# A change to a kernel

A Trainium2 kernel in raw Bass. Each change is traced through the code before it is run; then its result is given, and at the end why.

## The inputs

From the reference program:

~~~python
D_MODEL = 1024
BATCH = 1
SEQ = 512
DEPTH = 1
MIX_WIDTH = D_MODEL
HGRN_WIDTH = MIX_WIDTH // 2
HGRN_HEADS = 4
HGRN_HEAD_DIM = HGRN_WIDTH // HGRN_HEADS
CONV_WIDTH = MIX_WIDTH - HGRN_WIDTH
CONV_GROUPS = 8
CONV_K = 3
FFN_CONV_K = 3
D_FF = 2816
CHUNK = 64
EPS = 1e-6
IN_COLS = 4 * HGRN_WIDTH + 3 * CONV_WIDTH
DEPTH_2 = 2
N_A_LAYERS = DEPTH_2 // 2
N_B_LAYERS = DEPTH_2 - N_A_LAYERS
POOL_WINDOWS = (2, 4, 8, 16)
N_POOL_GROUPS = len(POOL_WINDOWS)
POOL_GROUP = D_MODEL // N_POOL_GROUPS
N_HEADS = 16
QK_NOPE_DIM = 128
QK_ROPE_DIM = 64
QK_DIM = QK_NOPE_DIM + QK_ROPE_DIM
V_DIM = 128
Q_LORA_RANK = 256
KV_LORA_RANK = 128
ROPE_THETA = 10000.0
Q_BLOCK = 128
RMS_EPS = 1e-6
_drawn_inputs = setup_inputs
def setup_inputs(seed=0):
    out = dict(first_inputs(seed))
    for name, value in second_inputs(seed + 1).items():
        if name != "x":
            out[name + "_2"] = value
    return out
def setup_inputs(seed=0):
    import zlib
    import numpy as np
    out = dict(_drawn_inputs(seed))
    spreads = {}
    factors = {'ffn_pre_norm_2': 8.0,
     'mix_norm_2': 6.092,
     'ffn_post_norm_2': 8.0,
     'pool_scale_2': 5.784,
     'kv_in_norm_2': 8.0,
     'ckv_norm_2': 22.654,
     'q_lora_norm_2': 8.0,
     'final_norm_2': 8.042}
    for name, (base, spread) in spreads.items():
        noise = np.random.default_rng([zlib.crc32(name.encode()), seed]).standard_normal(out[name].shape)
        drawn = base * np.exp(spread * noise) if base else spread * noise
        out[name] = __import__('jax').numpy.asarray(drawn.astype(out[name].dtype))
    for name, factor in factors.items():
        out[name] = (out[name] * factor).astype(out[name].dtype)
    return out
~~~

## The kernel

This version passes the check below. Parts that the changes do not touch are left out, as marked.

~~~python
from contextlib import ExitStack
import concourse.bass as bass
from concourse import mybir
F32 = mybir.dt.float32
F32R = mybir.dt.float32r
BF16 = mybir.dt.bfloat16
U8 = mybir.dt.uint8
ACT = mybir.ActivationFunctionType
ALU = mybir.AluOpType
AX_X = mybir.AxisListType.X
P = 128
T = 512
# ... lines 13 to 15 left out
FT = FF // P
TC = T // P
UC = 256
UNIT = DT * UC
# ... lines 20 to 23 left out
QR = 2
EPS = 1e-6
RING = 4
LOG_EXP = "natural_log_exp_and_others"
LEVELS = [1, 2, 4, 8, 16, 32, 64]
QUARTERS = 4
# ... lines 30 to 44 left out
UB, GB = {}, {}
_u = _g = 0
for _name, _nu, _ng in PHASES:
    UB[_name], GB[_name] = _u, _g
# ... lines 49 to 56 left out
CHUNKS = [2, 3, 3, 3]
# ... lines 58 to 60 left out
HT = T // 2
# ... lines 62 to 94 left out
def build(nc, A, out):
    ctx = ExitStack()
    with ctx:
        def sb(name, shape, dt=F32, where=ctx):
            return where.enter_context(nc.sbuf_tensor(name, shape, dt))
        def sem(name):
            return ctx.enter_context(nc.semaphore(name))
        xT = sb("xT", [P, DT * T])
        raw = sb("raw", [P, 2 * UNIT])
        whi = sb("whi", [P, 2 * UNIT], F32R)
        wlo = sb("wlo", [P, 2 * UNIT], F32R)
        R = sb("R", [P, T])
        acc = sb("acc", [P, T])
        sq = sb("sq", [P, 2 * T])
        work = sb("work", [P, 6 * T])
        Tt, At, Ut = (work[:, 2 * j * T:2 * (j + 1) * T] for j in range(3))
# ... lines 111 to 123 left out
        rowsum = sb("rowsum", [P, 8])
# ... lines 125 to 205 left out
        KN = sb("KN", [P, 4 * T], F32, at)
        QN = sb("QN", [P, 4 * T], F32, at)
        VV = sb("VV", [P, TC * 512], F32, at)
        QRt = sb("QRt", [P, 2 * T], F32, at)
        Prb = sb("Prb", [P, 10 * P], F32, at)
        rope_q = sb("rope_q", [P, 2 * T], F32, at)
        ckhi = sb("ckhi", [P, T], F32R, at)
        cklo = sb("cklo", [P, T], F32R, at)
        cqhi = sb("cqhi", [P, QR * T], F32R, at)
        cqlo = sb("cqlo", [P, QR * T], F32R, at)
# ... lines 216 to 223 stand in the diff
        ring, stat, misc = banks[:RING], banks[4], banks[5]
        bank_x, bank_y, bank_d = ([banks[b] for b in pair] for pair in ((0, 3), (1, 5), (2, 6)))
        plain_banks = [[banks[0:2], banks[2:4]], [banks[5:7], [banks[7], banks[4]]]]
        first_down, later_down = (0, 1, 2, 3, 4, 5, 6, 7), (0, 1, 2, 7, 4, 3, 5, 6)
        U_BANKS = (0, 1, 2, 7), (3, 5, 6, 0)
        Z_BANKS = 4, 7, 5, 6
# ... lines 230 to 246 left out
        qrope_turned = sem("qrope_turned")
# ... lines 248 to 252 left out
        groups_done = sem("groups_done")
        evacuated = sem("evacuated")
# ... lines 255 to 275 left out
        small_root = sem("small_root")
# ... lines 277 to 309 left out
        mixed_ready = sem("mixed_ready")
        inv_loaded = sem("inv_loaded")
        small_step = sem("small_step")
# ... lines 313 to 323 stand in the diff
        exp_ready = sem("exp_ready")
        recip_ready = sem("recip_ready")
        probs_ready = sem("probs_ready")
# ... lines 327 to 331 left out
        outlo_ready = sem("outlo_ready")
# ... lines 333 to 363 left out
        def tile(t, k, n=T):
            return t[:, k * n:(k + 1) * n] if isinstance(k, int) else t[:, bass.ds(k * n, n)]
# ... lines 366 to 368 left out
        def slot(t, n, kt=DT, width=UC):
# ... lines 370 to 402 left out
        def _(sp):
# ... lines 404 to 420 left out
            for j, part in enumerate([1, 0, 5, 6, 4, 3, 2]):
# ... lines 422 to 425 left out
                if j == 0:
                    for name, n in VECTORS:
                        if COL[name]:
                            sp.dma_start(rows[COL[name]:COL[name] + n, 0:P], vector_rows(name)).then_inc(rows_loaded, 16)
                    taps = A["ffn_conv_w"].rearrange("a b (k p) -> (a b k) p", p=P)
                    sp.dma_start(rows[0:88, P:2 * P], taps[0:88]).then_inc(rows_loaded, 16)
                    sp.dma_start(rows[0:44, 2 * P:3 * P], taps[88:132]).then_inc(rows_loaded, 16)
                    for dst, name in ((wide_masks, "masks"), (wide_causal, "causal"), (perm, "perm")):
                        sp.dma_start(dst[:, :], A[name]).then_inc(consts_loaded, 16)
            def column_blocks(name, w, ksplit, unroll=False):
                nk = len(ksplit)
                for i in steps(sp, 2, unroll):
                    for b in range(2):
                        k0 = 0
                        for j, kt in enumerate(ksplit):
                            s = (b * nk + j) % 2
                            c0 = i * (2 * UC) + b * UC
                            src = w[:, k0:k0 + kt, c0:c0 + UC] if isinstance(c0, int) else \
# ... lines 444 to 456 left out
            def ffn(m, between=None):
# ... lines 458 to 460 left out
                for c, pairs in enumerate(CHUNKS):
                    kt = 2 * pairs
# ... lines 463 to 476 left out
            sp.wait_ge(m7_done, strassen_no(1, FT // 2 - 1, 1) + 1)
            sp.dma_start(inv[:, :], A["inv_count"].to_broadcast([P, 4 * 16])).then_inc(inv_loaded, 16)
# ... lines 479 to 484 left out
            def load_rope_kv():
                sp.wait_ge(down_done, group_no(3, 0, 0))
                sp.dma_start(rope_kv[:, :], A["rope"]).then_inc(rope_kv_loaded, 16)
# ... lines 488 to 494 left out
            r0, r1 = raw[:, 0:UNIT], raw[:, UNIT:UNIT + 512]
            def quarter_weights(q):
                def cols_of(t):
                    return t[:, q * 512:(q + 1) * 512] if isinstance(q, int) else t[:, bass.ds(q * 512, 512)]
                def heads(t, e0, e1):
                    return uq[:, t, q * 4:(q + 1) * 4, e0:e1] if isinstance(q, int) else \
                        uq[:, t, bass.ds(q * 4, 4), e0:e1]
                sp.wait_ge(wlo_ready[0], split_count(q * 2 + UB["attn"], 0) - 4)
                if not isinstance(q, int):
                    sp.wait_ge(keys_split, 1)
                sp.dma_start(r0[:, 0:512], cols_of(uk)).then_inc(part_loaded, 16)
                sp.dma_start(r0[:, 512:1024], cols_of(uv)).then_inc(part_loaded, 16)
                sp.dma_start(r0[:, 1024:1536].rearrange("p (h e) -> p h e", h=4),
                             heads(0, 0, NOPE)).then_inc(part_loaded, 16)
                sp.dma_start(r0[:, 1536:2048].rearrange("p (h e) -> p h e", h=4),
                             heads(1, 0, NOPE)).then_inc(raw_ready[0], 16)
                sp.wait_ge(wlo_ready[1], split_count(q * 2 + (UB["attn"] + 1), 1) - 4)
                sp.dma_start(r1[:, 0:256].rearrange("p (h e) -> p h e", h=4),
# ... lines 513 to 524 stand in the diff
            sp.dma_start(g_row[:, :], A["final_norm_2"].rearrange("(o d) -> o d", o=1).to_broadcast([P, D])
                         ).then_inc(g_row_loaded, 16)
            for c in range(TC):
                if c in (0, 2, 3):
                    sp.wait_ge(scaled_vec, (1, 0, 2, 3)[c])
                if c in (1, 3):
                    sp.wait_ge(scaled_act, (0, 1, 0, 2)[c])
                sp.dma_start(out[0, c * P:(c + 1) * P, :], ob[:, c * D:(c + 1) * D]).then_inc(stored, 16)
            sp.wait_ge(stored, 16 * TC)
        @block.gpsimd
        def _(pool):
            nc.gpsimd.memset(ones[:, :], 1.0).then_inc(ones_ready, 1)
            nc.gpsimd.memset(eps[:, :], EPS).then_inc(ones_ready, 1)
            def rope_lo(n):
                pool.wait_ge(whi_ready[1], split_count(n, 1))
                c = slice(UNIT, UNIT + 512)
                nc.gpsimd.tensor_tensor(wlo[:, c], raw[:, c], whi[:, c].bitcast(F32), ALU.subtract
                                        ).then_inc(wlo_ready[1], 4)
            def split_lo(n, s):
                pool.wait_ge(whi_ready[s], split_count(n, s))
                c = slice(s * UNIT, (s + 1) * UNIT)
                nc.gpsimd.tensor_tensor(wlo[:, c], raw[:, c], whi[:, c].bitcast(F32), ALU.subtract
                                        ).then_inc(wlo_ready[s], 4)
            def sum_squares(name, splits=()):
# ... lines 549 to 551 left out
                for k in range(1, ADDS[name] + 1):
# ... lines 553 to 558 left out
                    nc.gpsimd.tensor_tensor(acc[:, :], a0, tile(sq, k % 2), ALU.add).then_inc(acc_added, 1)
            def unit_sums(m, i, h):
# ... lines 561 to 567 left out
                nc.gpsimd.tensor_tensor(a21, a11, a21, ALU.subtract).then_inc(adds_done[h], 1)
                pool.wait_ge(adds_done[h], base + 1)
                nc.gpsimd.tensor_tensor(s2, s1, a11, ALU.subtract).then_inc(adds_done[h], 1)
                pool.wait_ge(adds_done[h], base + 3)
                nc.gpsimd.tensor_tensor(s4, a12, s2, ALU.subtract).then_inc(adds_done[h], 1)
            def ffn_sums(m):
                for pos in range(4):
                    n = 4 * (m - 1) + pos
                    t, last = t_sums[pos % 2], t_last[:, pos * HT:(pos + 1) * HT]
# ... lines 577 to 581 left out
                    nc.gpsimd.tensor_tensor(t.rearrange("p (o c) -> p o c", o=3)[:, 0::2, :], parts[:, 1::2, :],
                                            parts[:, 0:2, :], ALU.subtract).then_inc(tsum_added, 1)
                    pool.wait_ge(tsum_added, 3 * n + 1)
                    nc.gpsimd.tensor_tensor(t[:, HT:2 * HT], w[3], t[:, 0:HT], ALU.subtract).then_inc(tsum_added, 1)
                    pool.wait_ge(tsum_added, 3 * n + 2)
                    nc.gpsimd.tensor_tensor(last, w[2], t[:, HT:2 * HT], ALU.subtract).then_inc(tsum_added, 1)
# ... lines 588 to 597 left out
            for l, hs in enumerate(LEVELS):
# ... lines 599 to 603 left out
                nc.gpsimd.tensor_tensor(e[:, :, 0, :], ref, b[:, :, 0, :], ALU.subtract).then_inc(level_arg, 1)
                nc.gpsimd.tensor_tensor(e[:, :, 1, :], b[:, :, 1, :], ref, ALU.subtract).then_inc(level_arg, 1)
# ... lines 606 to 637 left out
        def _(a):
# ... lines 639 to 704 left out
            def root(name, dst=None, sums=None):
                j = NORM[name]
                dst, sums = R[:, :] if dst is None else dst, stat[:, :] if sums is None else sums
# ... lines 708 to 776 left out
            def project(name, ksplit, norm, unroll=False, t=xT, limit=UNITS, after=None, seam=False):
                nk = len(ksplit)
                nc.scalar.preload_act_table_set(LOG_EXP)
                for i in steps(a, 2, unroll):
                    for b in range(2):
# ... lines 782 to 793 left out
                        for f in range(2):
# ... lines 795 to 801 left out
                            if seam:
                                a.wait_ge(groups_done, k + (GB[name] + 1))
                                src = ring[gr][:, :]
                            else:
                                a.wait_ge(evacuated, k + (GB[name] + 1))
                                src = tile(t, k)
# ... lines 808 to 831 left out
            def up(m, norm=None, conv=False):
                name = f"up{m}"
                gb, hb = GB[name], FT * m
# ... lines 835 to 883 left out
            def fill_down(m, c, b):
# ... lines 885 to 890 left out
                dst = sxhi[b // 2][:, 0:w] if s else whi[:, (b // 2) * UNIT:(b // 2) * UNIT + w]
# ... lines 892 to 902 left out
            def keep(m, i, h, which):
                u = strassen_no(m, i, h)
                done, kept_, src, at_ = {
# ... lines 906 to 1026 left out
            for u in range(2):
                for c in (0, 2):
                    a.wait_ge(u_done, 4 * u + c + 1)
                    nc.scalar.activation(mixed_u[:, c * D + u * T:c * D + (u + 1) * T], banks[U_BANKS[u][c]][:, :],
                                         ACT.Copy, scale=rcol[:, c:c + 1]).then_inc(u_act, 1)
# ... lines 1032 to 1052 left out
            def keys_hi(n, q, c0, c1, more):
                a.wait_ge(raw_ready[0], (n - 0) * 8 + 16)
                a.wait_ge(part_loaded, q * 48 + 48)
                nc.scalar.activation(whi[:, c0:c1], raw[:, c0:c1], ACT.Copy).then_inc(whi_ready[0], more)
            def rope_hi(n, q, value):
                a.wait_ge(raw_ready[1], (n - 1) * 8 + 16)
                a.wait_ge(rope_part_loaded, q * 16 + 16)
                a.wait_ge(groups_done, value)
                c = slice(UNIT, UNIT + 512)
                nc.scalar.activation(whi[:, c], raw[:, c], ACT.Copy).then_inc(whi_ready[1], 4)
            def query_hi(j):
# ... lines 1064 to 1088 stand in the diff
                def exps(h, i0=0, i1=TC):
                    for i in range(i0, i1):
                        e = 4 * h + i
                        a.wait_ge(negmax_ready, q * 16 + (e + 1))
                        c = 4 * (h % 2) + i
                        off = i * (i + 1) // 2 * P
                        nc.scalar.activation(probs(h)[:, off:off + (i + 1) * P], ring[i][:, 0:(i + 1) * P],
                                             ACT.Exp, bias=negmax[:, c:c + 1], scale=float((NOPE + ROPE) ** -0.5),
                                             accum_out=rowsum[:, c:c + 1]).then_inc(exp_ready, 1)
                exps(0)
                for h in range(4):
                    if h < 3:
                        exps(h + 1, 0, TC - 1 if h < 2 else TC)
                    if h < 3:
                        a.wait_ge(turned_ready, q * 12 + (3 * h + 2))
                        nc.scalar.activation(PT[:, 4 * P:7 * P], banks[5][:, 0:3 * P], ACT.Copy
                                             ).then_inc(turned_act, 1)
                    else:
                        a.wait_ge(turned_ready, q * 12 + (3 * h + 1))
                        nc.scalar.activation(PT[:, 0:4 * P], banks[4][:, 0:4 * P], ACT.Copy).then_inc(turned_act, 1)
                    a.wait_ge(turned_ready, q * 12 + (3 * h + 3))
                    nc.scalar.activation(PT[:, 7 * P:10 * P], banks[6][:, 0:3 * P], ACT.Copy).then_inc(turned_act, 1)
# ... lines 1111 to 1113 left out
                    nc.scalar.activation(tile(oThi, q * 4 + h), banks[7][:, :], ACT.Copy).then_inc(outhi_ready, 1)
# ... lines 1115 to 1135 left out
            a.wait_ge(small_root, smalls[0])
            a.wait_ge(rows_taken, DT)
            for c, d in ((1, slice(D, 2 * D)), (3, slice(3 * D + D // 2, 4 * D))):
                nc.scalar.activation(ob[:, d], ob[:, d], ACT.Copy, scale=rcol[:, c:c + 1]).then_inc(scaled_act, 1)
        @block.tensor
        def _(pe):
            def unit_ready(n, s):
                pe.wait_ge(wlo_ready[s], split_count(n, s))
# ... lines 1144 to 1147 left out
            def three(bank, whi_, wlo_, xhi, xlo, first, last):
                nc.tensor.matmul(bank, wlo_, xhi, start=first, stop=False)
                nc.tensor.matmul(bank, whi_, xlo, start=False, stop=False)
                return nc.tensor.matmul(bank, whi_, xhi, start=False, stop=last)
# ... lines 1152 to 1203 left out
            def up_unit(n, s, g, xg, order=range(DT)):
                unit_ready(n, s)
                w, wl = slot(whi, s), slot(wlo, s)
                for f in range(2):
                    bank_free(g + f)
                    bank = ring[(2 * s + f) % RING][:, :]
# ... lines 1210 to 1378 left out
            def old_ffn(m, norm):
# ... lines 1380 to 1382 left out
                for f in range(2):
                    pe.wait_ge(wlo_ready[0], split_count(n, 0) - 2 + 2 * f)
                    bank_free(GB[name] + 4 + f)
                    for k in range(DT):
                        last = three(ring[f][:, :], slot(whi, 0)[:, k, f * P:(f + 1) * P],
# ... lines 1388 to 1494 left out
            def turn_rows(k):
                bank = banks[turn_banks[k]]
# ... lines 1497 to 1503 left out
            def last_down(group):
                kt = 2 * CHUNKS[3]
# ... lines 1506 to 1525 left out
            def down_chunk(m, c):
                kt = 2 * CHUNKS[c]
                last = PAIR0[c] + CHUNKS[c] - 1
                def group(g, ks):
                    b, f = g // 2, g % 2
                    n, s = down_no(m, c, b), b % 2
                    if ks[0] == 0:
                        pe.wait_ge(wlo_ready[s], split_count(n, s))
                        pe.wait_ge(out_taken, 2 * unit_no(m, last, int(g > 4)) + 2 if c else
                                   2 * unit_no(m, int(g > 3), int(g in (2, 3, 4, 7))) + 2)
                        if group_no(m, c, g) >= 8:
                            pe.wait_ge(down_taken, group_no(m, c, g) - 7)
                    o = (b // 2) * UNIT
                    for k in ks:
                        pe.wait_ge(pair_ready, pair_no(m, PAIR0[c] + k // 2) + 1)
                        at_ = slice(k * UC + f * P, k * UC + (f + 1) * P)
                        if s:
                            left, left_lo = sxhi[b // 2][:, at_], sxlo[b // 2][:, at_]
                        else:
                            left, left_lo = whi[:, o + at_.start:o + at_.stop], wlo[:, o + at_.start:o + at_.stop]
                        ins = three(banks[(later_down if c else first_down)[g]][:, :], left, left_lo, tile(chi, k), tile(clo, k),
                                    k == 0, k == kt - 1)
                    if ks[-1] == kt - 1:
                        ins.then_inc(down_done, 1)
# ... lines 1550 to 1573 left out
            for w in range(4):
# ... lines 1575 to 1579 left out
                for c in range(TC):
# ... lines 1581 to 1584 left out
                    bank = banks[U_BANKS[u][c]][:, half * UC:(half + 1) * UC]
# ... lines 1586 to 1601 left out
            for k in range(DT):
                w, bank = k // 2, banks[Z_BANKS[k % 4]]
# ... lines 1604 to 1621 left out
            def narrow(name, norm, counts, bank0):
                for u in range(2):
                    unit_ready(UB[name] + u, u)
                    bank_free(GB[name] + u)
                    w, wl = slot(whi, u, DT, P), slot(wlo, u, DT, P)
                    for k in range(DT):
                        pe.wait_ge(xg_ready, XG[name] + k + 1)
                        m = three(ring[bank0 + u][:, :], w[:, k, :], wl[:, k, :], tile(xghi_kv if name == "kv" else xghi, k),
# ... lines 1630 to 1635 left out
            def key_extras():
# ... lines 1637 to 1639 left out
                nc.tensor.matmul(banks[7][:, :], perm[:, :], Ut[:, T:2 * T], start=True, stop=True
                                 ).then_inc(key_turned, 1)
            ffn(3, one_by_one, key_extras, (3, 0, 1))
            narrow("dq", "mix1", (1, 3), 0)
# ... lines 1644 to 1664 stand in the diff
                    if n == 7:
                        pe.wait_ge(small_log, 7)
                        pe.wait_ge(outlo_ready, q * 4 + 1)
                    if n > 7:
                        pe.wait_ge(evacuated, q * 14 + (gb + n - 7))
                    return banks[n % 8][:, :]
                def queries(x, n):
                    bank = group(n)
                    for kt in range(QR):
                        o = 1024 + kt * 512 + x * P
# ... lines 1675 to 1689 stand in the diff
                    three(group(6 + x), ckhi[:, c], cklo[:, c], w0[0][:, 512:1024], w0[1][:, 512:1024],
                          True, True).then_inc(groups_done, 1)
                for x in range(4):
# ... lines 1693 to 1699 stand in the diff
                        if h == 0:
                            if i == 3:
                                pe.wait_ge(evacuated, q * 14 + (gb + 12))
                        else:
                            pe.wait_ge(exp_ready, q * 16 + (4 * (h - 1) + i + 1))
# ... lines 1705 to 1724 stand in the diff
                        scores(h + 1, 0, TC - 1 if h < 2 else TC)
                    if h == 0:
                        pe.wait_ge(evacuated, q * 14 + (gb + 14))
                    for i in range(TC):
                        pe.wait_ge(probs_ready, q * 16 + (4 * h + i + 1))
                        off = i * (i + 1) // 2
                        for j in range(i + 1):
                            bank, at_ = [(banks[4], i), (banks[5], i - 1), (banks[6], i - 2), (banks[6], 2)][j]
                            m = nc.tensor.transpose(bank[:, at_ * P:(at_ + 1) * P],
# ... lines 1734 to 1740 left out
                    pe.wait_ge(outlo_ready, q * 4 + (h + 1))
                    seg = 0
                    for j in range(TC):
                        if j == (1 if h == 3 else 0):
                            pe.wait_ge(turned_vec, q * 4 + (h + 1))
                        elif j < 3:
                            pe.wait_ge(turned_act, q * 8 + (2 * h + (2 if j == 2 else 1)))
                        n = (TC - j) * P
                        m = nc.tensor.matmul(banks[7][:, j * P:T], VV[:, j * 512 + h * P:j * 512 + (h + 1) * P],
# ... lines 1750 to 1755 stand in the diff
            project("w_o", [8, 8], oThi, oTlo, outlo_ready, 1)
            ffn(4, one_by_one, lambda: sum_norm("post1"))
            pe.wait_ge(square_ready, DT * (NORM["final"] + 1))
            for c in range(TC):
                ins = nc.tensor.matmul(banks[2][:, c:c + 1], sq[:, T + c * P:T + (c + 1) * P], ones[:, 0:1],
# ... lines 1761 to 1763 left out
        def _(v):
            def split_lo(n, s):
                v.wait_ge(whi_ready[s], split_count(n, s))
                c = slice(s * UNIT, (s + 1) * UNIT)
                nc.vector.tensor_tensor(wlo[:, c], raw[:, c], whi[:, c].bitcast(F32), ALU.subtract
                                        ).then_inc(wlo_ready[s], 4)
            def xg_lo(xg, pos, k, t, gain, w=None):
# ... lines 1771 to 1773 left out
                if gain is None:
                    ins = nc.vector.tensor_tensor(tile(lo, k), t, hi, ALU.subtract)
# ... lines 1776 to 1823 left out
            def take(l, g):
                v.wait_ge(evacuated, g)
                for h in range(HH):
                    v.wait_ge(groups_done, g + 1)
                    nc.vector.copy_predicated(
                        SD[:, h * TC * P:(h + 1) * TC * P].rearrange("p (c t) -> p c t", c=TC),
                        mask[:, l:l + 1, :].to_broadcast([P, TC, P]),
                        ring[g % RING][:, :].rearrange("p (c t) -> p c t", c=TC)).then_inc(evacuated, 1)
                    g += 1
                return g
# ... lines 1834 to 2027 left out
            def up(m, norm=None, conv=False):
                name = f"up{m}"
                gb, hb = GB[name], FT * m
# ... lines 2031 to 2113 left out
            def take_unit(m, i, h):
                u = strassen_no(m, i, h)
                t = (Tt, At)[h]
                taken = 2 * unit_no(m, i, h)
# ... lines 2118 to 2265 left out
            for w in range(4):
                s0, b0 = span(w + 1), w * SPAN
                v.wait_ge(span_added, 3 + w)
                nc.vector.scalar_tensor_tensor(bands[:, b0 + 16:b0 + 16 + P], s0[:, 16:16 + P], 0.5 ** (w + 1),
                                               ident[:, :], ALU.mult, ALU.subtract).then_inc(band_ready, 1)
# ... lines 2271 to 2307 left out
            ck, krope = Ut[:, 0:T], Ut[:, T:2 * T]
            k0, k1 = kvt[:, 0:T], kvt[:, T:2 * T]
            v.wait_ge(groups_done, g + 2)
            nc.vector.tensor_tensor(ck, ring[2][:, :], R[:, :], ALU.mult).then_inc(evacuated, 2)
            v.wait_ge(evacuated, g + 2)
            v.wait_ge(groups_done, g + 4)
            nc.vector.tensor_tensor(krope, ring[3][:, :], R[:, :], ALU.mult).then_inc(evacuated, 2)
# ... lines 2315 to 2320 left out
            nc.vector.tensor_tensor(k0, banks[7][:, :], rope_kv[:, T:2 * T], ALU.mult).then_inc(ck_ready, 1)
            nc.vector.tensor_tensor(krope, krope, rope_kv[:, 0:T], ALU.mult).then_inc(ck_ready, 1)
            v.wait_ge(ck_ready, 2)
            nc.vector.tensor_tensor(krope, krope, k0, ALU.add).then_inc(ck_ready, 1)
            v.wait_ge(small_root, 6)
# ... lines 2326 to 2336 stand in the diff
                    nc.vector.tensor_tensor(cklo[:, :], Ut[:, 0:T], ckhi[:, :].bitcast(F32), ALU.subtract
                                            ).then_inc(latent_split, 1)
                else:
                    nc.vector.scalar_tensor_tensor(tile(cqlo, j - 1), tile(At, j - 1), col("q_lora_norm_2", j - 1),
                                                   tile(cqhi, j - 1).bitcast(F32), ALU.mult, ALU.subtract
                                                   ).then_inc(latent_split, 1)
            rstd("mix1")
            g = GB["dq"]
            for u in range(2):
                v.wait_ge(groups_done, g + (1, 4)[u])
                nc.vector.tensor_tensor(tile(At, u), ring[u][:, :], R[:, :], ALU.mult).then_inc(evacuated, (1, 3)[u])
                v.wait_ge(evacuated, g + (1, 4)[u])
                nc.vector.tensor_tensor(tile(PT, u), tile(At, u), tile(At, u), ALU.mult).then_inc(small_step, 1)
                if u == 0:
                    latent_lo(0)
                    v.wait_ge(whi_ready[0], split_count(UB["attn"], 0) - 2)
                    nc.vector.tensor_tensor(wlo[:, 0:1024], raw[:, 0:1024], whi[:, 0:1024].bitcast(F32), ALU.subtract
                                            ).then_inc(keys_split, 1)
            latent_lo(1)
            latent_lo(2)
            for s, n, c in ((0, UB["attn"], slice(1024, UNIT)), (1, UB["attn"] + 1, slice(UNIT, UNIT + 512))):
                v.wait_ge(whi_ready[s], split_count(n, s))
                nc.vector.tensor_tensor(wlo[:, c], raw[:, c], whi[:, c].bitcast(F32), ALU.subtract
                                        ).then_inc(wlo_ready[s], 4)
            scale = float((NOPE + ROPE) ** -0.5)
            v.wait_ge(rope_q_loaded, 16)
            gb = GB["attn"]
# ... lines 2364 to 2374 stand in the diff
                    v.wait_ge(groups_done, q * 14 + (gb + n + 1))
                    nc.vector.tensor_tensor(dst, banks[n % 8][:, :], R[:, :], ALU.mult).then_inc(evacuated, 1)
# ... lines 2377 to 2395 stand in the diff
                    nc.vector.tensor_tensor(tile(QRs, j), tile(QRs, j), rope_q[:, T:2 * T], ALU.mult
                                            ).then_inc(qrope_part, 1)
                for j in range(2):
                    v.wait_ge(qrope_part, q * 4 + (j + 3))
# ... lines 2400 to 2406 stand in the diff
                        v.wait_ge(scores_ready, q * 16 + (e + 1))
                        nc.vector.tensor_reduce(rowmax[:, c:c + 1], ring[i][:, 0:(i + 1) * P], AX_X, ALU.max
                                                ).then_inc(max_part, 1)
# ... lines 2410 to 2412 left out
                def normalise(h):
                    c0 = 4 * (h % 2)
                    v.wait_ge(exp_ready, q * 16 + (4 * h + 4))
                    nc.vector.reciprocal(rowinv[:, c0:c0 + 4], rowsum[:, c0:c0 + 4]).then_inc(recip_ready, 1)
# ... lines 2417 to 2424 left out
                for h in range(4):
# ... lines 2426 to 2431 left out
                        v.wait_ge(turned_ready, q * 12 + (3 * h + 2))
                        nc.vector.tensor_copy(PT[:, 4 * P:7 * P], banks[5][:, 0:3 * P]).then_inc(turned_vec, 1)
                    if h < 2:
# ... lines 2435 to 2443 stand in the diff
                    nc.vector.tensor_tensor(tile(oTlo, q * 4 + h), banks[7][:, :],
                                            tile(oThi, q * 4 + h).bitcast(F32), ALU.subtract
                                            ).then_inc(outlo_ready, 1)
                    if last and h == 1:
# ... lines 2448 to 2453 stand in the diff
            def after_block(b):
                for pos in ((0,), (1,), (), (2, 3))[b]:
                    plain_vec(4, pos)
            project("w_o", [8, 8], xT, 1.0, unroll=True, after=after_block)
            def last_tail(m):
                def take_rows(k):
                    f = slice(k * P, (k + 1) * P)
# ... lines 2461 to 2480 left out
            v.wait_ge(small_root, 8)
# ... lines 2482 to 2529 left out
~~~

## The check

Each version is built for the chip and then run in the instruction-level simulator with its race detector on. The run must end, and the outputs must be finite and agree with the reference within bounds. A version can fail by a data race, a semaphore race, a deadlock, NaN or inf, wrong values, a read of memory that it has not written, or a refusal by the build. The simulator fills memory that was never written with NaN and refuses most reads of bytes that still belong to an earlier tile.

## Change 1, to the kernel above

~~~diff
--- before.py
+++ after.py
@@ -216,8 +216,11 @@
         PT = sb("PT", [P, 10 * P], F32, at)
         at.close()
         kept = [kept0[:, :], sq[:, :]]
-        QRr = Prb[:, 0:2 * T]
-        QRs = work[:, 2 * T:4 * T]
+        QRr, QRs = sq[:, :], work[:, 4 * T:6 * T]
+        rope_lo_part = [Tt[:, j * T:(j + 1) * T] for j in range(2)]
+        halves_at = UNIT + 512
+        rope_two = [t[:, halves_at + e * T:halves_at + (e + 1) * T] for t in (whi, wlo) for e in range(2)]
+        rope_key = [t[:, halves_at + 2 * T:halves_at + 3 * T] for t in (whi, wlo)]
         def probs(h):
             return work[:, 2 * T:2 * T + 10 * P] if h % 2 == 0 else Prb[:, :]
         banks = [ctx.enter_context(nc.psum_tensor(f"bank{b}", [P, 512], F32)) for b in range(8)]
@@ -313,11 +316,15 @@
         ck_ready = sem("ck_ready")
         rope_kv_loaded = sem("rope_kv_loaded")
         rope_q_loaded = sem("rope_q_loaded")
-        latent_ready = sem("latent_ready")
         latent_hi = sem("latent_hi")
         latent_split = sem("latent_split")
         qrope_part = sem("qrope_part")
         qrope_ready = sem("qrope_ready")
+        rope_hi_done = sem("rope_hi_done")
+        rope_lo_done = sem("rope_lo_done")
+        rope_moved = [sem("rope_moved0"), sem("rope_moved1")]
+        rope_key_hi = sem("rope_key_hi")
+        rope_key_ready = sem("rope_key_ready")
         scores_ready = sem("scores_ready")
         max_part = sem("max_part")
         negmax_ready = sem("negmax_ready")
@@ -513,12 +520,30 @@
                              heads(0, NOPE, NOPE + ROPE)).then_inc(rope_part_loaded, 16)
                 sp.dma_start(r1[:, 256:512].rearrange("p (h e) -> p h e", h=4),
                              heads(1, NOPE, NOPE + ROPE)).then_inc(raw_ready[1], 16)
+            def turn_queries(q, taken):
+                sp.wait_ge(evacuated, taken)
+                for b in range(4):
+                    src, dst = slice(b * 32, b * 32 + 32), slice((b ^ 1) * 32, (b ^ 1) * 32 + 32)
+                    sp.dma_start(QRs[dst, :], QRr[src, :]).then_inc(qrope_turned, 16)
+            def join_halves(q):
+                for j in range(2):
+                    sp.wait_ge(rope_lo_done, q * 2 + (j + 1))
+                    sp.dma_start(rope_two[2 * j][64:128, :].bitcast(F32), rope_lo_part[j][0:64, :]
+                                 ).then_inc(rope_moved[j], 16)
+                    sp.dma_start(rope_two[2 * j + 1][0:64, :].bitcast(F32), rope_lo_part[j][64:128, :]
+                                 ).then_inc(rope_moved[j], 16)
             quarter_weights(0)
             sp.wait_ge(down_done, group_no(4, 0, 0))
             sp.dma_start(rope_q[:, :], A["rope"]).then_inc(rope_q_loaded, 16)
-            with sp.Fori(1, QUARTERS) as q:
+            quarter_weights(1)
+            turn_queries(0, GB["attn"] + 6)
+            join_halves(0)
+            with sp.Fori(2, QUARTERS) as q:
                 quarter_weights(q)
-            sp.wait_ge(qrope_turned, QUARTERS * 64)
+                turn_queries(q - 1, q * 14 + (GB["attn"] - 12))
+                join_halves(q - 1)
+            turn_queries(QUARTERS - 1, (QUARTERS - 1) * 14 + GB["attn"] + 2)
+            join_halves(QUARTERS - 1)
             column_blocks("w_o", kp(A["w_o_2"][0]), [8, 8])
             ffn(4)
             sp.wait_ge(m7_done, strassen_no(4, FT // 2 - 1, 1) + 1)
@@ -1064,25 +1089,25 @@
                 a.wait_ge(evacuated, GB["dq"] + (1, 4)[j])
                 nc.scalar.activation(tile(cqhi, j), tile(At, j), ACT.Copy, scale=col("q_lora_norm_2", j)
                                      ).then_inc(latent_hi, 1)
-            def turn_queries(q):
-                a.wait_ge(evacuated, q * 14 + (GB["attn"] + 6))
-                for b in range(4):
-                    src, dst = slice(b * 32, b * 32 + 32), slice((b ^ 1) * 32, (b ^ 1) * 32 + 32)
-                    nc.scalar.dma_start(QRs[dst, :], QRr[src, :]).then_inc(qrope_turned, 16)
+            def rope_queries_hi(q):
+                for j in range(2):
+                    a.wait_ge(qrope_ready, q * 2 + (j + 1))
+                    nc.scalar.activation(rope_two[2 * j], tile(QRt, j), ACT.Copy).then_inc(rope_hi_done, 1)
+                    nc.scalar.activation(rope_two[2 * j + 1][64:128, :], QRt[64:128, j * T:(j + 1) * T], ACT.Copy
+                                         ).then_inc(rope_hi_done, 1)
             a.wait_ge(groups_done, GB["dq"] + 1)
             keys_hi(UB["attn"], 0, 0, 1024, 2)
-            a.wait_ge(latent_ready, 1)
+            a.wait_ge(ck_ready, 4)
             nc.scalar.activation(ckhi[:, :], Ut[:, 0:T], ACT.Copy).then_inc(latent_hi, 1)
             keys_hi(UB["attn"], 0, 1024, UNIT, 2)
             query_hi(0)
             rope_hi(UB["attn"] + 1, 0, GB["dq"] + 4)
             query_hi(1)
+            nc.scalar.activation(rope_key[0], Ut[:, T:2 * T], ACT.Copy).then_inc(rope_key_hi, 1)
             root_of(R[:, :], banks[7][:, :], QR * P, query_sums, 1)
             def attend(q):
-                if isinstance(q, int):
-                    turn_queries(q)
-                else:
-                    turn_queries(q)
+                rope_queries_hi(q)
+                if not isinstance(q, int):
                     rope_hi(q * 2 + (UB["attn"] + 3), q + 1, q * 14 + (GB["attn"] + 6))
                     a.wait_ge(groups_done, q * 14 + (GB["attn"] + 14))
                     keys_hi(q * 2 + (UB["attn"] + 2), q + 1, 0, UNIT, 4)
@@ -1644,21 +1669,31 @@
             w0 = whi[:, 0:UNIT], wlo[:, 0:UNIT]
             w1 = whi[:, UNIT:2 * UNIT], wlo[:, UNIT:2 * UNIT]
             gb = GB["attn"]
-            def keys(x):
+            def keys(x, bank):
                 c = slice(x * P, (x + 1) * P)
-                three(banks[x][:, :], w0[0][:, c], w0[1][:, c], ckhi[:, :], cklo[:, :], True, True
+                three(banks[bank][:, :], w0[0][:, c], w0[1][:, c], ckhi[:, :], cklo[:, :], True, True
                       ).then_inc(groups_done, 1)
             pe.wait_ge(keys_split, 1)
             pe.wait_ge(latent_split, 1)
             for x in range(4):
                 if x == 1:
                     pe.wait_ge(evacuated, GB["dq"] + 4)
-                keys(x)
+                keys(x, x)
             pe.wait_ge(small_step, 3)
             nc.tensor.matmul(banks[7][:, :], ones[:, :], PT[:, 0:T], start=True, stop=False)
             nc.tensor.matmul(banks[7][:, :], ones[:, :], PT[:, T:2 * T], start=False, stop=True
                              ).then_inc(query_sums, 1)
             pe.wait_ge(rstd_log, NORM["mix1"] + 1)
+            def rope_queries(bank):
+                for j in range(2):
+                    for kt in range(QR):
+                        o = kt * 256 + j * P
+                        m = three(banks[bank + j][:, :], w1[0][:, o:o + P], w1[1][:, o:o + P],
+                                  tile(cqhi, kt), tile(cqlo, kt), kt == 0, kt == QR - 1)
+                    m.then_inc(groups_done, 1)
+            unit_ready(UB["attn"] + 1, 1)
+            pe.wait_ge(latent_split, 1 + QR)
+            rope_queries(4)
             def attend(q):
                 last = isinstance(q, int)
                 def group(n):
@@ -1675,15 +1710,6 @@
                         m = three(bank, w0[0][:, o:o + P], w0[1][:, o:o + P],
                                   tile(cqhi, kt), tile(cqlo, kt), kt == 0, kt == QR - 1)
                     m.then_inc(groups_done, 1)
-                unit_ready(q * 2 + (UB["attn"] + 1), 1)
-                pe.wait_ge(latent_split, 1 + QR)
-                for j in range(2):
-                    bank = group(4 + j)
-                    for kt in range(QR):
-                        o = kt * 256 + j * P
-                        m = three(bank, w1[0][:, o:o + P], w1[1][:, o:o + P],
-                                  tile(cqhi, kt), tile(cqlo, kt), kt == 0, kt == QR - 1)
-                    m.then_inc(groups_done, 1)
                 unit_ready(q * 2 + UB["attn"], 0)
                 for x in range(4):
                     c = slice(x * P, (x + 1) * P)
@@ -1693,7 +1719,7 @@
                     queries(x, 10 + x)
                 def scores(h, i0=0, i1=TC):
                     if h % 2 == 0:
-                        pe.wait_ge(qrope_ready, q * 2 + (h // 2 + 1))
+                        pe.wait_ge(rope_moved[h // 2], q * 32 + 32)
                     for i in range(i0, i1):
                         if i == i0:
                             pe.wait_ge(evacuated, q * 14 + (gb + 11 + h))
@@ -1705,20 +1731,24 @@
                         n = (i + 1) * P
                         nc.tensor.matmul(ring[i][:, 0:n], QN[:, h * T + i * P:h * T + (i + 1) * P],
                                          KN[:, h * T:h * T + n], start=True, stop=False)
-                        r = (h // 2) * T + i * P
-                        nc.tensor.matmul(ring[i][:, 0:n], QRt[:, r:r + P], Tt[:, (h % 2) * T:(h % 2) * T + n],
-                                         start=False, stop=False)
+                        for key in rope_key:
+                            nc.tensor.matmul(ring[i][:, 0:n], rope_two[h][:, i * P:(i + 1) * P], key[:, 0:n],
+                                             start=False, stop=False)
                         nc.tensor.matmul(ring[i][:, i * P:n], identb[:, :], causal[:, :],
                                          start=False, stop=True).then_inc(scores_ready, 1)
                 def next_keys(h):
                     if last:
                         return
+                    for x in (0, 1) if h == 2 else (2, 3):
+                        pe.wait_ge(exp_ready, q * 16 + (4 * 3 + x + 1))
                     if h == 2:
+                        unit_ready(q * 2 + (UB["attn"] + 3), 1)
+                        rope_queries(0)
+                    else:
                         unit_ready(q * 2 + (UB["attn"] + 2), 0)
-                    for x in (0, 1) if h == 2 else (2, 3):
-                        if h == 2:
-                            pe.wait_ge(exp_ready, q * 16 + (4 * 3 + x + 1))
-                        keys(x)
+                        for x in range(2):
+                            keys(x, 2 + x)
+                pe.wait_ge(rope_key_ready, 1)
                 scores(0)
                 for h in range(4):
                     if h < 3:
@@ -1750,6 +1780,9 @@
                                              PT[:, seg:seg + n], start=(j == 0), stop=(j == TC - 1))
                         seg += n
                     m.then_inc(out_ready, 1)
+                if not last:
+                    for x in range(2, 4):
+                        keys(x, 2 + x)
             with pe.Fori(0, QUARTERS - 1) as q:
                 attend(q)
             attend(QUARTERS - 1)
@@ -2326,11 +2359,8 @@
             nc.vector.scalar_tensor_tensor(ck, ck, col("ckv_norm_2", 0), k1, ALU.mult, ALU.mult).then_inc(ck_ready, 1)
             ffn(3, None, plain_tail("dq", "mix_norm_2", 8))
             v.wait_ge(groups_done, GB["dq"])
-            nc.vector.memset(Tt[64:128, 0:T], 0.0)
-            nc.vector.memset(Tt[0:64, T:2 * T], 0.0).then_inc(outlo_ready, 1)
+            nc.vector.memset(rowsum[:, :], 0.0).then_inc(outlo_ready, 1)
             v.wait_ge(ck_ready, 4)
-            nc.vector.tensor_copy(Tt[0:64, 0:T], Ut[0:64, T:2 * T])
-            nc.vector.tensor_copy(Tt[64:128, T:2 * T], Ut[64:128, T:2 * T]).then_inc(latent_ready, 1)
             def latent_lo(j):
                 v.wait_ge(latent_hi, j + 1)
                 if j == 0:
@@ -2364,11 +2394,30 @@
             for b in (0, 2):
                 minus = rope_q[b * 32:b * 32 + 32, T:2 * T]
                 nc.vector.tensor_scalar(minus, minus, -1.0, None, ALU.mult).then_inc(sin_signed, 1)
-            def take_keys(q, x):
-                v.wait_ge(groups_done, q * 14 + (gb + x + 1))
-                nc.vector.tensor_copy(tile(KN, x), banks[x][:, :]).then_inc(evacuated, 1)
+            def take_keys(q, x, n):
+                v.wait_ge(groups_done, q * 14 + (gb + n + 1))
+                nc.vector.tensor_copy(tile(KN, x), banks[n][:, :]).then_inc(evacuated, 1)
+            def take_rope(q, n):
+                for j in range(2):
+                    v.wait_ge(groups_done, q * 14 + (gb + n + j + 1))
+                    nc.vector.tensor_tensor(tile(QRr, j), banks[n + j][:, :], R[:, :], ALU.mult).then_inc(evacuated, 1)
+            def rope_cosines(q, n):
+                for j in range(2):
+                    v.wait_ge(evacuated, q * 14 + (gb + n + j + 1))
+                    nc.vector.tensor_tensor(tile(QRt, j), tile(QRr, j), rope_q[:, 0:T], ALU.mult
+                                            ).then_inc(qrope_part, 1)
+            def rope_queries_lo(q, j):
+                v.wait_ge(rope_hi_done, q * 4 + (2 * j + 2))
+                nc.vector.tensor_tensor(rope_lo_part[j].bitcast(F32R), tile(QRt, j), rope_two[2 * j].bitcast(F32),
+                                        ALU.subtract).then_inc(rope_lo_done, 1)
             for x in range(4):
-                take_keys(0, x)
+                take_keys(0, x, x)
+            v.wait_ge(rope_key_hi, 1)
+            nc.vector.tensor_tensor(rope_key[1], Ut[:, T:2 * T], rope_key[0].bitcast(F32), ALU.subtract
+                                    ).then_inc(rope_key_ready, 1)
+            v.wait_ge(small_root, 7)
+            take_rope(0, 4)
+            rope_cosines(0, 4)
             def attend(q):
                 last = isinstance(q, int)
                 def take(n, dst):
@@ -2377,19 +2426,6 @@
                 def take_values(n):
                     v.wait_ge(groups_done, q * 14 + (gb + n + 1))
                     nc.vector.tensor_copy(tile(VV, n - 6), banks[n % 8][:, :]).then_inc(evacuated, 1)
-                v.wait_ge(small_root, 7)
-                for j in range(2):
-                    take(4 + j, tile(QRr, j))
-                take_values(6)
-                take_values(7)
-                for j in range(2):
-                    v.wait_ge(evacuated, q * 14 + (gb + 5 + j))
-                    nc.vector.tensor_tensor(tile(QRt, j), tile(QRr, j), rope_q[:, 0:T], ALU.mult
-                                            ).then_inc(qrope_part, 1)
-                take_values(8)
-                take_values(9)
-                for j in range(2):
-                    take(10 + j, tile(QN, j))
                 v.wait_ge(qrope_turned, q * 64 + 64)
                 v.wait_ge(sin_signed, 2)
                 for j in range(2):
@@ -2400,7 +2436,11 @@
                     nc.vector.tensor_tensor(tile(QRt, j), tile(QRt, j), tile(QRs, j), ALU.add
                                             ).then_inc(qrope_ready, 1)
                 for j in range(2):
-                    take(12 + j, tile(QN, 2 + j))
+                    take_values(6 + 2 * j)
+                    take_values(7 + 2 * j)
+                    rope_queries_lo(q, j)
+                for j in range(4):
+                    take(10 + j, tile(QN, j))
                 def maxes(h, i0=0, i1=TC):
                     for i in range(i0, i1):
                         e, c = 4 * h + i, 4 * (h % 2) + i
@@ -2435,9 +2475,12 @@
                         maxes(h + 1, TC - 1)
                     if h < 3:
                         normalise(h + 1)
-                    if h > 1 and not last:
-                        for x in (0, 1) if h == 2 else (2, 3):
-                            take_keys(q + 1, x)
+                    if h == 2 and not last:
+                        take_rope(q + 1, 0)
+                    elif h == 3 and not last:
+                        take_keys(q + 1, 0, 2)
+                        take_keys(q + 1, 1, 3)
+                        rope_cosines(q + 1, 0)
                     if last and h == 2:
                         half_lo(UB["w_o"], 0, 1)
                     v.wait_ge(outhi_ready, q * 4 + (h + 1))
@@ -2448,6 +2491,9 @@
                         half_lo(UB["w_o"], 0, 0)
                     elif last and h == 3:
                         split_lo(UB["w_o"] + 1, 1)
+                if not last:
+                    take_keys(q + 1, 2, 4)
+                    take_keys(q + 1, 3, 5)
             with v.Fori(0, QUARTERS - 1) as q:
                 attend(q)
             attend(QUARTERS - 1)
~~~

### Trace

1. The hunks, in order.
 - Buffers: QRr moves from Prb to `sq`, and QRs from work[2T:4T] to work[4T:6T]. `rope_lo_part` is placed in Tt, and `rope_two` and `rope_key` in the upper part of slot 1 of whi/wlo.
 - Semaphores: `latent_ready` goes; six are added.
 - SP: `turn_queries` and the new `join_halves` are issued here. `quarter_weights(1)` is peeled out of the loop, and the final `qrope_turned` wait goes.
 - ACT: `rope_queries_hi` and a copy into `rope_key[0]` are added. `ck_ready` 4 replaces `latent_ready`.
 - PE: rope groups move ahead of the quarter, in banks 4,5 first and banks 0,1 later. Keys go to banks 2..5 in later quarters. Scores use two F32R rope matmuls.
 - DVE: a `rowsum` memset replaces the Tt memsets. `take_rope`, `rope_cosines` and `rope_queries_lo` are added, and the takes are reordered.

2. Extents. UNIT = 8*256 = 2048, so whi and wlo have 4096 columns. `halves_at` = 2560. rope_two fills 2560..3584 and rope_key 3584..4096, an exact fit. Rope weights occupy 2048..2560. `rope_hi` and `rope_lo` write only `slice(UNIT, UNIT + 512)`, so there is no overlap. No SBUF tensor is added.

3. Values. List order gives rope_two[0],[1] in whi and [2],[3] in wlo. For pair j, ACT writes hi into all of rope_two[2j], and hi into rows 64:128 of rope_two[2j+1]. DMA puts lo rows 0:64 into rows 64:128 of [2j], and lo rows 64:128 into rows 0:64 of [2j+1]. Head 2j is [hi; lo] and head 2j+1 is [lo; hi]. The key must hold the same 64 rows in both halves. The removed copies took Ut[0:64] for even heads and Ut[64:128] for odd heads, so both halves hold the rope key. The sum over `rope_key` gives (hi+lo)(khi+klo). The values are right, and every row is written.

4. Legality. The DMA goes F32 to F32 through `.bitcast(F32)`, so it does not cast, which the Trainium skill's DMA page would reserve for GpSimd. DVE writes `rope_lo_part` as F32R, so the moved bytes are already rounded. Both DVE inputs start at partition 0. ACT keeps 64:128 on both sides.

5. Group counts. Quarter 0 has keys as groups 0..3 (banks 0..3), rope as 4,5 (banks 4,5), values 6..9 and queries 10..13. Later quarters have rope as 0,1 (banks 0,1), keys 0,1 as 2,3 (banks 2,3) and keys 2,3 as 4,5 (banks 4,5). Group n < 8 is always in bank n, so `evacuated, q * 14 + (gb + n - 7)` still frees the right bank. DVE takes run in that order: `take_rope(q + 1, 0)`, `take_keys(q + 1, 0, 2)`, `(1, 3)`, then `(2, 4)`, `(3, 5)`. Each quarter totals 6+4+4 = 14.

6. SP thresholds. turn_queries(0) waits for gb+6, when both rope takes are in. Loop q=2 waits for 28+gb-12 = gb+16 = 14+gb+2, correct for quarter 1. Loop q=3 gives gb+30 = 28+gb+2. The last is 42+gb+2. These close.

7. Does `quarter_weights(1)` lose a needed wait? With q an int, `sp.wait_ge(keys_split, 1)` is skipped. It guarded DVE's read of raw[0:1024]. The remaining wait asks for quarter 0's slot-0 `wlo_ready`, raised by the later DVE subtract on 1024:UNIT. The Trainium skill's tensor-engine page calls the VectorE queue strict FIFO and the vector page says the next op waits for the pipe to empty, so that later completion implies the earlier read ended. This order rests on DVE alone, not on two DMAs. ACT's read of raw was awaited by DVE through `whi_ready`. A detector that demanded an explicit semaphore would complain; the old code's unincremented `memset(Tt[64:128, 0:T])`, covered by the following increment, relied on the same order.

8. Is Ut free when turn_queries(0) writes QRs? Readers are ACT's ckhi and rope_key copies and DVE's cklo and rope_key[1]. DVE waits `rope_key_hi`, makes rope_key[1], and only then does take_rope raise `evacuated` to gb+6. The ACT copies precede that. Ut's content is final by `ck_ready` 4.

9. QRs overlaps even probs: work[1024:2304] against work[2048:3072]. Quarter q+1's DMA needs take_rope(q+1), which needs rope groups issued in `next_keys(2)`. The call is in left-out lines after the head-2 transpose loop. Matmuls complete in program order, so the transposes of probs(2) have ended. In the other direction, exps(0) of q+1 follows `rope_queries_hi`, whose j=1 wait on `qrope_ready` comes after both DVE adds that read QRs.

10. QRr in sq. Quarter q+1's take_rope follows DVE's `qrope_turned` wait, so the DMA reads are over, and DVE's own waits on `qrope_part` cover the cosines. The first use follows the mix1 root and `small_root` 7. QRt is rewritten by rope_cosines at h=3, after `rope_hi_done` was awaited in both lo passes.

11. rope_two reuse. ACT's overwrite in q+1 comes after exps(3), hence after scores(3). DMA over rope_two[2j][64:128] waits `rope_lo_done`, raised after DVE read it. PE waits `rope_moved[h // 2]` for q*32+32, the full total of two DMAs, and no later DMA can add before that wait is passed. Tt is rewritten only after DVE saw scores that followed those moves.

12. First use of slot 1's upper part: dq's width-P slot spans 2048..3072. ACT writes rope_key after `rope_hi(..., GB["dq"] + 4)`, so PE has finished dq. For w_o at the end, DVE's `split_lo(UB["w_o"] + 1, 1)` is at h == 3, after scores(3). ACT's hi split is in left-out lines. If it is in 1111-1113 at h of 2 or 3, or later, it follows exps(3), already awaited. The exact place is not shown.

13. Banks. rope_queries(0) waits exp_ready 13 and 14 for banks 0,1; `next_keys(3)` waits 15 and 16 for banks 2,3. keys(2),(3) go to banks 4,5 after the head-3 output matmuls, which waited `turned_act` for bank 4 and `turned_vec` for bank 5. At quarter 0, banks 4,5 are written after `rstd_log`. Closed by those waits.

14. KN reuse: tiles 0,1 are rewritten at h=3 and tiles 2,3 after it, each behind a PE group issued after scores(3).

15. Cycle check. DVE attend(0) needs SP's turn, behind quarter_weights(1), which needs only quarter-0 splits made before attend. SP loop q=2 needs quarter-1 splits. Those follow ACT's rope_hi and keys_hi in attend(0), which need 14 groups of quarter 0, and these need no rope halves. q=3 repeats this one quarter later. ACT's rope_hi for quarter 2 comes after rope_queries_hi(1), whose turn is behind quarter_weights(2), already loading. join_halves j=0 needs ACT and DVE progress and PE's values 6 and 7, which come before that quarter's scores. DVE's take_rope at h=2 needs exps(3) and the rope split, both ahead. No cycle.

16. `outlo_ready` still gets its first increment from the rowsum memset, so group 7's `q * 4 + 1` is met. `rowsum` is written by ACT much later, behind negmax.

17. No fault follows. The riskiest new access is the DMA into QRs over the tail of probs(2), closed by take_rope's `groups_done` wait behind the transposes. Remaining doubt lies with the skipped keys_split wait and the unseen ACT split of w_o. The forecast is a pass.

Verdict before the run: it passes the check (chance of passing: 80 in 100).

### Result

The version passed the check. It also gave the right result on a Trainium2 chip.

## Why change 1 passed

A near version failed with a data race:

~~~text
RaceCondition: Single-core race (core 0)
WRITE(whi) without proper synchronization with prior op READ(whi) which is DVE instruction #1112, but this WRITE is only synchronized with DVE instructions through #1111.
Prior Instruction I-20736 : DVE TensorTensor out=[dt.float32r@wlo_set+2048:[[4096, 128], [1, 2048]]] in=[dt.float32@raw_set+2048:[[4096, 128], [1, 2048]], dt.float32@whi_set+2048:[[4096, 128], [1, 2048]]] op=AluOpType.subtract  update:S[wlo_ready1]+=4
Current Instruction I-3471 : ACT Activation out=[dt.float32r@whi_set+3584:[[4096, 128], [1, 512]]] in=[dt.float32@work_set+2560:[[3072, 128], [1, 512]], 0, 1, 0] func=ActivationFunctionType.Copy  update:S[rope_key_hi]++1
~~~

From that version to this one:

~~~diff
--- before.py
+++ after.py
@@ -1100,9 +1100,9 @@
             a.wait_ge(ck_ready, 4)
             nc.scalar.activation(ckhi[:, :], Ut[:, 0:T], ACT.Copy).then_inc(latent_hi, 1)
-            nc.scalar.activation(rope_key[0], Ut[:, T:2 * T], ACT.Copy).then_inc(rope_key_hi, 1)
             keys_hi(UB["attn"], 0, 1024, UNIT, 2)
             query_hi(0)
             rope_hi(UB["attn"] + 1, 0, GB["dq"] + 4)
             query_hi(1)
+            nc.scalar.activation(rope_key[0], Ut[:, T:2 * T], ACT.Copy).then_inc(rope_key_hi, 1)
             root_of(R[:, :], banks[7][:, :], QR * P, query_sums, 1)
             def attend(q):
@@ -1695,5 +1695,4 @@
             pe.wait_ge(latent_split, 1 + QR)
             rope_queries(4)
-            pe.wait_ge(rope_key_ready, 1)
             def attend(q):
                 last = isinstance(q, int)
@@ -1750,4 +1749,5 @@
                         for x in range(2):
                             keys(x, 2 + x)
+                pe.wait_ge(rope_key_ready, 1)
                 scores(0)
                 for h in range(4):
@@ -2383,7 +2383,4 @@
                     nc.vector.tensor_tensor(wlo[:, 0:1024], raw[:, 0:1024], whi[:, 0:1024].bitcast(F32), ALU.subtract
                                             ).then_inc(keys_split, 1)
-            v.wait_ge(rope_key_hi, 1)
-            nc.vector.tensor_tensor(rope_key[1], Ut[:, T:2 * T], rope_key[0].bitcast(F32), ALU.subtract
-                                    ).then_inc(rope_key_ready, 1)
             latent_lo(1)
             latent_lo(2)
@@ -2416,4 +2413,7 @@
             for x in range(4):
                 take_keys(0, x, x)
+            v.wait_ge(rope_key_hi, 1)
+            nc.vector.tensor_tensor(rope_key[1], Ut[:, T:2 * T], rope_key[0].bitcast(F32), ALU.subtract
+                                    ).then_inc(rope_key_ready, 1)
             v.wait_ge(small_root, 7)
             take_rope(0, 4)
~~~

The easiest place to break was the ACT copy into `rope_key[0]`. It writes whi columns 3584 to 4095, which lie inside slot 1. The split through `wlo_ready[1]` reads whi over all 2048 columns of that slot, although PE's dq operand spans only 2048 to 3071.

In the near version the copy stood right after the `ckhi` copy. The message pairs it with DVE #1112, which reads whi+2048, 2048 wide, and updates `wlo_ready1` by 4. ACT was ordered only through DVE #1111. That split is likely dq's unit 1; the message does not name the unit.

Here the copy follows `rope_hi(UB["attn"] + 1, 0, GB["dq"] + 4)`. That call waits for `groups_done` to reach dq+4. PE gives that count after `unit_ready(UB[name] + u, u)` with u = 1, so after the split's increment. Its wait on `raw_ready[1]` leads there too, since SP waits on `wlo_ready[1]` before that load. ACT's queue is FIFO, so the copy comes after both waits.

The rule, that a write must be ordered after an earlier read on another engine, comes from the message. The skill's overview agrees that engines are unordered without semaphores. The chip run gave the right result.

The trace in hindsight. The forecast was right. Step 12 decided it, with the right line but only part of the reason: "so PE has finished dq" tracks PE's 1024 columns. The reader at risk was DVE's 2048-column split, which the same wait covers.

Step 7 is false where it says "the next op waits for the pipe to empty": the Trainium skill's vector page adds that a next op that is not held starts earlier. Its FIFO order stands. The pass settles the skipped `keys_split` wait for the detector, and also the unseen w_o split on ACT.

Step 9 rested on the left-out call of `next_keys(2)`, and step 12 on that w_o split. The other recounts (gb+16, gb+30, 14 groups a quarter, columns 2560 to 4096) hold.

To carry over. When a buffer is placed in the unused tail of a shared slot, check the full width of every split or copy that still sweeps the slot, and find the wait that orders the first new write after it.
